# A change to a kernel

A Trainium2 kernel in Tile. Each change is traced through the code before it is run; then its result is given, and at the end why.

## The inputs

From the reference program:

~~~python
D_MODEL = 1024
BATCH = 1
SEQ = 1024
DEPTH = 1
SSM_D_INNER = D_MODEL
SSM_HEAD_DIM = 64
SSM_HEADS = SSM_D_INNER // SSM_HEAD_DIM
SSM_GROUPS = 4
SSM_D_STATE = 128
SSM_CONV = 4
SSM_CHUNK = 128
SSM_CONV_DIM = SSM_D_INNER + 2 * SSM_GROUPS * SSM_D_STATE
SB_HEAD_DIM = 128
SB_HEADS = 4
SB_QBLK = 128
NSA_HEAD_DIM = 64
NSA_Q_HEADS = 8
NSA_KV_HEADS = 2
CMP_STRIDE = 16
CMP_LEN = 2 * CMP_STRIDE
SEL_BLOCK = 64
N_SEL = 8
WINDOW = 512
NSA_QBLK = 32
D_FF = 11 * D_MODEL // 4
FFN_CONV = 3
NORM_EPS = 1e-6
NEG = -1e30
BIG = 1e30
IN_SPLIT_SIZES = (SSM_D_INNER, SSM_CONV_DIM, SSM_HEADS, 3 * SB_HEADS * SB_HEAD_DIM,
                  NSA_Q_HEADS * NSA_HEAD_DIM, 6 * NSA_KV_HEADS * NSA_HEAD_DIM, 3 * NSA_Q_HEADS, 3 * D_MODEL)
D_IN = sum(IN_SPLIT_SIZES)
kernel_name = "hybrid_ssd_stickbreak_nsa_block"
~~~

The reference program's inputs, by name, type and shape:

~~~text
x: float32 [1, 1024, 1024]
pre_mix_norm: float32 [1, 1024]
w_in: float32 [1, 1024, 9000]
ssm_conv_w: float32 [1, 4, 2048]
ssm_conv_b: float32 [1, 2048]
ssm_dt_bias: float32 [1, 16]
ssm_a_log: float32 [1, 16]
ssm_d: float32 [1, 16]
ssm_norm: float32 [1, 1024]
cmp_pos_k: float32 [1, 32, 64]
cmp_w1_k: float32 [1, 2048, 64]
cmp_w2_k: float32 [1, 64, 64]
cmp_pos_v: float32 [1, 32, 64]
cmp_w1_v: float32 [1, 2048, 64]
cmp_w2_v: float32 [1, 64, 64]
w_br_ssm: float32 [1, 1024, 1024]
w_br_sb: float32 [1, 512, 1024]
w_br_nsa: float32 [1, 512, 1024]
w_out: float32 [1, 1024, 1024]
post_mix_norm: float32 [1, 1024]
pre_ffn_norm: float32 [1, 1024]
ffn_w_up: float32 [1, 1024, 5632]
ffn_conv_w: float32 [1, 3, 5632]
ffn_conv_b: float32 [1, 5632]
ffn_w_down: float32 [1, 2816, 1024]
post_ffn_norm: float32 [1, 1024]
~~~

## The kernel

This version passes the check below. Parts that the changes do not touch are left out, as marked.

~~~python
import itertools
from contextlib import ExitStack
import numpy as np
import concourse.bass as bass
import concourse.tile as tile
from concourse import mybir
from concourse._compat import with_exitstack
F32 = mybir.dt.float32
R32 = mybir.dt.float32r
BF = mybir.dt.bfloat16
AF = mybir.ActivationFunctionType
OP = mybir.AluOpType
AX = mybir.AxisListType.X
PSUM = bass.MemoryType.PSUM
DRAM = bass.MemoryType.DRAM
T = 1024
DM = 1024
EPS = 1e-6
NEG = -1e30
NFF = 22
HEADS_G = 4
SB_SCALE = 128.0 ** -0.5
PV_PRE, PV_FFN, PV_SSM, PV_D, PV_CW, PV_CB, PV_FW, PV_FB, PV_PM, PV_PF = np.cumsum(
    [0, 8, 8, 8, 8, 64, 16, 132, 44, 8]).tolist()
PV_N = PV_PF + 8
C_ID, C_TI, C_MD, C_ME, C_TS, C_NT, C_SM = [128 * i for i in range(7)]
C_N = 8 * 128
SWAP = 32, 127
# ... lines 29 to 69 left out
    add = np.where(valid, np.where(forced, f(1e30), f(0)), f(NEG)).astype(f)
# ... lines 71 to 74 left out
def layout(a):
    def units(w, cols, width=128):
        w = w[:, cols]
        k = w.shape[0] // 128
        u = w.shape[1] // width
        return np.ascontiguousarray(
            w.reshape(k, 128, u, width).transpose(2, 1, 0, 3).reshape(u, 128, k * width))
    def per_channel(v):
        v = v.reshape(-1, v.shape[-1] // 128, 128) if v.ndim > 1 else v.reshape(1, -1, 128)
        return v.transpose(2, 1, 0).reshape(128, -1)
# ... lines 85 to 89 left out
    XB, SB, NQ, NK, NG, MG, DT = 1024, 3088, 4624, 5136, 5904, 5928, 3072
# ... lines 91 to 100 left out
    out = {}
    for i, (c0, c1) in enumerate(TM_CHUNKS):
        u = w[:, tm[c0:c1]].reshape(4, 2, 128, c1 - c0).transpose(0, 2, 1, 3)
        out[f"wtm{i}"] = np.ascontiguousarray(u.reshape(4, 128, 2 * (c1 - c0)))
    xorder = np.concatenate([np.r_[2 * q:2 * q + 2, 8 + q, 12 + q] for q in range(4)])
    ch = (xorder[:, None] * 128 + ar(128)).reshape(-1)
    forder = np.stack([ar(NFF), NFF + ar(NFF)], 1).reshape(-1)
    fch = (forder[:, None] * 128 + ar(128)).reshape(-1)
    pv = np.concatenate([
# ... lines 110 to 116 left out
    dn = g["ffn_w_down"]
    dns = [units(dn[c * 128:(c + n) * 128], ar(DM)) for c, n in DOWN]
    dns7 = [np.ascontiguousarray(dn[c * 128:(c + 4) * 128].reshape(2, 2, 128, 2, 2, 2, 128)
                                 .transpose(3, 5, 2, 1, 4, 0, 6).reshape(2, 2, 128, 1024)) for c in DOWN7]
    out.update(
        xT=np.ascontiguousarray(x.T), wfm=wfm, pv=np.ascontiguousarray(pv),
        hv=np.ascontiguousarray(np.stack([g["ssm_dt_bias"], g["ssm_a_log"]])),
        pos=np.ascontiguousarray(np.tile(np.stack([g["cmp_pos_k"], g["cmp_pos_v"]]).transpose(2, 0, 1), (2, 1, 1))
# ... lines 125 to 129 left out
        wb_nsa=units(g["w_br_nsa"], ar(DM)), wo=units(g["w_out"], ar(DM)),
        wup=units(up, fch), **{f"wdn{i}": d for i, d in enumerate(dns)},
        **{f"wds{i}": d for i, d in enumerate(dns7)})
    return out
TM_CHUNKS = [(0, 256), (256, 512), (512, 768), (768, 1064)]
DOWN7 = [4, 8, 12, 16]
DOWN = [(20, 2), (0, 4)]
LAST = [(0, 512), (512, 768), (768, 1024)]
START_GATES = 1
N_GATES = 12
SB_GATES = (12, 14, 16, 18, 22, 24)
SB_LATE = 24
NSA_FILL = (2, 0)
NSA_SLOTS = 9
NSA_LAG = 3
NSA_EARLY = 32
NSA_LEAD = 0
NSA_SWITCH = (10, 1)
MM_LAG = 3
SB_FILL = (2.2, 2.2, 2.2, 2)
SSD_AT = (0, 1, 8, 9)
X_BUFS = 36
W_BUFS = (3, 4, 4)
U_BUFS = 4
U0_BUFS = 6
U1_BUFS = 2
SNAPS = 6
OSQ = 6
ORDER7 = (1, 2, 6, 7, 5, 4, 3)
N_FIRST = 4
SB_SLO = 1
SB_WLO = 0
O_POOL = (0, 2)
H_POOL = (0, 1, 3, 5)
T_POOL = (range(8), (0, 1, 2))
T_AT = 3
@with_exitstack
def trunk(ctx: ExitStack, tc: tile.TileContext, A: dict, outT: bass.AP, dbg=None):
    nc = tc.nc
    act = nc.scalar.activation
    V, P = nc.vector, nc.gpsimd
    in_order = [False]
    def pe(f):
        def g(*a, **k):
            i = f(*a, **k)
            return tc.keep_in_program_order(i) if in_order[0] else i
        return g
    mm, tr = pe(nc.tensor.matmul), pe(nc.tensor.transpose)
    def fl(ap):
        return ap.bitcast(F32)
    cp = ctx.enter_context(tc.tile_pool(name="const", reuse_waits="tile", bufs=1))
    dram = ctx.enter_context(tc.tile_pool(name="scratch", reuse_waits="tile", bufs=1, space=DRAM))
    wp = ctx.enter_context(tc.tile_pool(name="w", reuse_waits="tile", bufs=1))
    TABLE = "natural_log_exp_and_others"
    nc.scalar.preload_act_table_set(TABLE)
    tab = cp.tile([128, C_N], F32, name="tab")
    pv = cp.tile([128, PV_N], F32, name="pv")
    ones = cp.tile([128, 128], F32, name="ones")
    V.memset(ones, 1.0)
    eps = cp.tile([128, 1], F32, name="eps")
# ... lines 190 to 192 left out
    rtab = cp.tile([128, 256], R32, name="rtab")
    tri_s_r, neg_tri_r = [rtab[:, 128 * i:128 * (i + 1)] for i in range(2)]
    sb_mask = tab[:, C_SM:C_SM + 256]
    def rsqrt_mean(r, v, ps, n):
        act(r, ps, AF.Ln, scale=1.0 / n, bias=eps)
        V.tensor_scalar(v, ps, 1.0 / n, EPS, op0=OP.mult, op1=OP.add)
        act(r, r, AF.Exp, scale=-0.5)
        V.tensor_tensor(v, v, r, op=OP.mult)
        V.scalar_tensor_tensor(v, v, -0.5, r, op0=OP.mult, op1=OP.mult)
        V.scalar_tensor_tensor(r, v, 1.5, r, op0=OP.add, op1=OP.mult)
    def sigmoid(dst, src):
        act(dst, src, AF.Exp, scale=-1.0)
        act(dst, dst, AF.Ln, bias=1.0)
        act(dst, dst, AF.Exp, scale=-1.0)
    def pvc(base, i, n=1):
        return pv[:, base + i:base + i + n]
    scr = {}
    def scratch(name, shape):
        scr[name] = dram.tile(shape, F32, name=name, tag=name)
        return scr[name]
# ... lines 213 to 217 left out
    def load_w(src, n, tiles=None, raw=None):
        if raw is None:
            raw = wp.tile([128, n], F32, name="wraw", bufs=2)
        nc.sync.dma_start(raw, src)
        hi, lo = tiles or (wp.tile([128, n], R32, name="whi", bufs=2), wp.tile([128, n], R32, name="wlo", bufs=2))
        act(hi, raw, AF.Copy)
        (V if tiles else P).tensor_tensor(lo, raw, fl(hi), op=OP.subtract)
        return hi, lo
    def fm_unit(pool, w, rhs, nk, halves=(0, 1)):
        hi, lo = w
        out = []
        for h in halves:
            ps = pool.tile([128, 512], F32, name="dense", tag="dense")
            for k in range(nk):
                s = slice(k * 128, (k + 1) * 128)
                for a, b in ((hi, 0), (hi, 1), (lo, 0)):
                    mm(ps, a[:, s], rhs(k, h)[b], start=k == 0 and a is hi and b == 0, stop=k == nk - 1 and a is lo)
            out.append(ps)
        return out
    def half_unit(pool, w, rhs, nk, h, out):
        ps = pool.tile([128, 512], F32, name="dense", tag="dense")
        out.append(ps)
        hi, lo = w
        for k in range(nk):
            s = slice(k * 128, (k + 1) * 128)
            for a, b in ((hi, 0), (hi, 1), (lo, 0)):
                mm(ps, a[:, s], rhs(k, h)[b], start=k == 0 and a is hi and b == 0, stop=k == nk - 1 and a is lo)
            yield
    def hs(h):
        return slice(h * 512, (h + 1) * 512)
    def conv(o, h, ps, taps, bias, halo):
        n = len(taps) - 1
        act(o, ps, AF.Identity, bias=bias, scale=taps[0])
        if h == 0:
            V.tensor_copy(halo[:, :n], ps[:, 512 - n:])
        for d in range(1, n + 1):
            V.scalar_tensor_tensor(o[:, d:], ps[:, :512 - d], taps[d], o[:, d:], op0=OP.mult, op1=OP.add)
            if h == 1:
                V.scalar_tensor_tensor(o[:, :d], halo[:, n - d:n], taps[d], o[:, :d], op0=OP.mult, op1=OP.add)
    st1 = ctx.enter_context(ExitStack())
    hx = ExitStack()
    hp = hx.enter_context(tc.tile_pool(name="hT", reuse_waits="tile", bufs=1))
    h_hi = hp.tile([128, 8, T], R32, name="h_hi")
    h_lo = hp.tile([128, 8, T], R32, name="h_lo")
    psd = st1.enter_context(tc.tile_pool(name="psd", reuse_waits="tile", bufs=2, space=PSUM))
    psa = st1.enter_context(tc.tile_pool(name="psa", reuse_waits="tile", bufs=1, space=PSUM))
    def h_rhs(k, h):
        s = slice(h * 512, (h + 1) * 512)
        return h_hi[:, k, s], h_lo[:, k, s]
    PS_BUFS = dict(s=2, t=2, o=1, b=1)
    def ps_(tag, dt=F32):
        return psa.tile([128, 512], dt, name="ps_" + tag, tag=tag, bufs=PS_BUFS[tag])
    def ps_s():
        return ps_("s")
    def ps_t():
        return ps_("t")
    def ps_o():
        return ps_("o")
    def ps_b(dt=F32):
        return ps_("b", dt)
    def ps_tb():
        return ps_("t", BF)
    early = ExitStack()
    xp = early.enter_context(tc.tile_pool(name="xt", side="right", reuse_waits="tile", bufs=1))
    def x_t(dt=R32):
        return xp.tile([128, 512], dt, name="x", bufs=X_BUFS)
    start = ExitStack()
    tmw = start.enter_context(tc.tile_pool(name="tm_w", side="right", reuse_waits="tile", bufs=1))
    n1 = ExitStack()
    n1p = n1.enter_context(tc.tile_pool(name="n1", side="right", reuse_waits="tile", bufs=1))
    def tm_part(ci, p, eng, tmw):
        n = 2 * (TM_CHUNKS[ci][1] - TM_CHUNKS[ci][0])
        raw = tmw.tile([128, 592], F32, name="traw", bufs=2)[:, :n]
        nc.sync.dma_start(raw, A[f"wtm{ci}"][p])
        hi = tmw.tile([128, 592], R32, name="thi", bufs=4)[:, :n]
        lo = tmw.tile([128, 592], R32, name="tlo", bufs=4)[:, :n]
        act(hi, raw, AF.Copy)
        eng.tensor_tensor(lo, raw, fl(hi), op=OP.subtract)
        return hi, lo
    def load_tm(ci, pool):
        return [tm_part(ci, p, P, pool) for p in range(4)]
    def tm_products(ps, ci, ws, t, k):
        n = TM_CHUNKS[ci][1] - TM_CHUNKS[ci][0]
        hi, lo = ws[k // 2]
        s = slice((k % 2) * n, (k % 2 + 1) * n)
        ts = slice(t * 128, (t + 1) * 128)
        for m, (a, b) in enumerate(((h_hi, hi), (h_hi, lo), (h_lo, hi))):
            mm(ps[:, :n], a[:, k, ts], b[:, s], start=k == 0 and m == 0, stop=k == 7 and m == 2)
# ... lines 306 to 318 left out
    def first_half(h, tiles):
        ss = n1p.tile([128, 512], F32, name="ss", bufs=2)
        for k in range(8):
# ... lines 322 to 326 left out
            else:
                sq = n1p.tile([128, 512], F32, name="sq", bufs=2)
# ... lines 329 to 337 left out
    def ps_d():
        return psd.tile([128, 512], F32, name="dense", tag="dense")
    def norm(h, ss):
        ps = ps_d()
        for n in range(4):
            mm(ps[:, n:n + 1], ss[:, n * 128:(n + 1) * 128], ones[:, 0:1], start=True, stop=True)
        rt, v, rq = [n1p.tile([128, 4], F32, name=f"r{n}", bufs=2) for n in "tvq"]
        rsqrt_mean(rt, v, ps[:, 0:4], DM)
        V.tensor_scalar(rq, rt, 0.125, None, op0=OP.mult)
        rb = n1p.tile([128, 4, 128], F32, name="rb")
# ... lines 348 to 352 left out
    def q_out(ci, t, ps, scale):
        q = tmw.tile([128, 256], F32, name="q_out", bufs=2)
        act(q, ps[:, :256], AF.Copy, scale=scale)
        nc.scalar.dma_start(q_d[ci, t], q)
    def normalise(h, r):
        for k in range(8):
            x = xs[h][k]
            V.scalar_tensor_tensor(x, x, pvc(PV_PRE, k), r, op0=OP.mult, op1=OP.mult)
            act(h_hi[:, k, hs(h)], x, AF.Copy)
            (P if k % 2 else V).tensor_tensor(h_lo[:, k, hs(h)], x, fl(h_hi[:, k, hs(h)]), op=OP.subtract)
# ... lines 363 to 365 left out
        for n, ps in enumerate(itertools.chain(*pss)):
            q_out(0, 4 * h + n, ps, rq[:, n:n + 1])
        normalise(h, r)
    n1.close()
    def token_major(ci, ws, evict):
        for t in range(8):
            ps = (ps_t, ps_s)[t % 2]()
            for k in range(8):
                tm_products(ps, ci, ws, t, k)
            evict(t, ps)
    token_major(1, load_tm(1, tmw), lambda t, ps: q_out(1, t, ps, 0.125))
    start.close()
    U_CMP, U_SB, U_SSM, U_GATE = 0, 2, 14, 38
    def unit_steps(u, evict):
        w = load_w(A["wfm"][u], 1024)
        for h in range(2):
            ps, = fm_unit(psd, w, h_rhs, 8, halves=(h,))
            evict(h, ps)
            yield
    def fine_steps(u, evict):
        w = load_w(A["wfm"][u], 1024)
        for h in range(2):
            out = []
            yield from half_unit(psd, w, h_rhs, 8, h, out)
            evict(h, out[0])
    class Fill:
        def __init__(self, *gens):
            self.g = itertools.chain(*gens)
        def take(self, n):
            for _ in itertools.islice(self.g, n):
                pass
        def rest(self):
            for _ in self.g:
                pass
    turn = [0]
    def weights7(wx, src0, src1, n):
        raws = []
        for m, src in enumerate((src0, src1)):
            raw = (wx if turn[0] % 3 == 2 else wp).tile([128, 1024], F32, name="wraw", bufs=1 + (turn[0] % 3 < 2))[:, :2 * n]
            turn[0] += 1
            nc.sync.dma_start(raw, src)
            raws.append(raw)
        a11, a12, a21, a22 = [r[:, s] for r in raws for s in (slice(0, n), slice(n, 2 * n))]
        whi, wlo = [wp.tile([128, 1024], R32, name=f"w{x}", bufs=2)[:, :2 * n] for x in ("hi", "lo")]
        ahi, alo = [wx.tile([128, 512], R32, name=f"a{x}", bufs=1)[:, :n] for x in ("hi", "lo")]
        act(whi, raws[0], AF.Copy)
        P.tensor_tensor(wlo, raws[0], fl(whi), op=OP.subtract)
        f31, f24 = [wx.tile([128, 1024], F32, name=f"uf{x}", bufs=1)[:, :2 * n] for x in range(2)]
        (h31, l31), (h24, l24) = [[wx.tile([128, 1024], R32, name=f"u{x}")[:, :2 * n] for x in ("hi", "lo")]
                                  for _ in range(2)]
        u3, u1, u2, u4 = [x[:, s] for x in (f31, f24) for s in (slice(0, n), slice(n, 2 * n))]
        P.tensor_tensor(u1, a21, a22, op=OP.add)
        P.tensor_tensor(u2, u1, a11, op=OP.add)
        P.tensor_tensor(u4, u2, a12, op=OP.add)
        act(h24, f24, AF.Copy)
        P.tensor_tensor(l24, f24, fl(h24), op=OP.subtract)
        P.tensor_tensor(u3, a11, a21, op=OP.add)
        act(h31, f31, AF.Copy)
        P.tensor_tensor(l31, f31, fl(h31), op=OP.subtract)
        act(ahi, a22, AF.Copy)
        P.tensor_tensor(alo, a22, fl(ahi), op=OP.subtract)
        lo, up = slice(0, n), slice(n, 2 * n)
        return {1: (whi[:, lo], wlo[:, lo]), 2: (whi[:, up], wlo[:, up]), 3: (h24[:, up], l24[:, up]),
                4: (ahi, alo), 5: (h31[:, up], l31[:, up]), 6: (h24[:, lo], l24[:, lo]), 7: (h31[:, lo], l31[:, lo])}
    def product(ps, w, rhs, q, first):
        hi, lo = w[q]
        for k, b in enumerate(rhs[q]):
            s = slice(k * 128, (k + 1) * 128)
            for n, (x, y) in enumerate(((hi, b[0]), (hi, b[1]), (lo, b[0]))):
                mm(ps, x[:, s], y, start=first and k == 0 and n == 0, stop=k == len(rhs[q]) - 1 and n == 2,
                   skip_group_check=True)
    def combos(b11, b12, b21, b22, eng):
        eng.tensor_tensor(b22, b12, b22, op=OP.subtract)
        eng.tensor_tensor(b12, b11, b12, op=OP.subtract)
        eng.tensor_tensor(b11, b22, b11, op=OP.subtract)
        eng.tensor_tensor(b21, b11, b21, op=OP.add)
    gp = hx.enter_context(tc.tile_pool(name="gp", reuse_waits="tile", bufs=2))
    def gates(j0, j1, steps=unit_steps):
        for j in range(j0, j1):
            def evict(h, ps):
                e = gp.tile([128, 512], F32, name="gate_e")
                sigmoid(e, ps)
                nc.sync.dma_start(g_d[j * 128:(j + 1) * 128, hs(h)], e)
            yield from steps(U_GATE + j, evict)
    s_d = scratch("s_d", [24 * 128, T])
    def ssm_units():
        wx = early.enter_context(tc.tile_pool(name="wx0", side="right", reuse_waits="tile", bufs=2))
        ev = early.enter_context(tc.tile_pool(name="ev", side="right", reuse_waits="tile", bufs=2))
# ... lines 454 to 468 left out
        def snap(ps):
            t = x_t(F32)
            act(t, ps, AF.Copy)
            return t
        for q, m in itertools.product(range(4), (0, 2, 1)):
            u0 = 6 * q + 2 * m
            halos = [ev.tile([128, 4], F32, name="halo", bufs=4) for _ in range(2)]
            def evict(n, h, ps):
                o = ev.tile([128, 512], F32, name="o")
                if m < 2:
                    cu = q * 4 + 2 * m + n
                    conv(o, h, ps, [pvc(PV_CW, 4 * cu + 3 - d) for d in range(4)], pvc(PV_CB, cu), halos[n])
                act(o, o if m < 2 else ps, AF.Silu)
                nc.sync.dma_start(s_d[(u0 + n) * 128:(u0 + n + 1) * 128, hs(h)], o)
# ... lines 483 to 506 left out
    keep = both.enter_context(tc.tile_pool(name="keep", side="right", reuse_waits="tile", bufs=1))
    dte = keep.tile([128, 2, 8, 16], F32, name="dte")
    dta = keep.tile([128, 8, 16], F32, name="dta")
    nac = keep.tile([128, 8, 16], F32, name="nac")
    eac = keep.tile([128, 8, 16], F32, name="eac")
    eend = keep.tile([128, 8, 16], F32, name="eend")
    ac_d = scratch("ac_d", [2, 8, 16, 128])
    sel = keep.tile([16, 8], R32, name="sel")
    V.tensor_tensor(sel, ident[0:16, 0:8], ident[0:16, 8:16], op=OP.add)
    ident_b = keep.tile([128, 128], BF, name="ident_b")
    V.tensor_copy(ident_b, ident)
    mask_d = keep.tile([128, 128], BF, name="mask_d")
# ... lines 519 to 522 left out
    hd = both.enter_context(tc.tile_pool(name="sb_ssd", side="right", reuse_waits="tile", bufs=2))
    def row_t(n, dt=F32):
        return hd.tile([128, T], dt, name=f"row{n}")
    def ssm_rows(q, ns, row=row_t):
        for n in ns:
            r = row(n)
            nc.sync.dma_start(r, s_d[(6 * q + n) * 128:(6 * q + n + 1) * 128, :])
            ssm[q].append(r)
# ... lines 531 to 536 left out
    lop = st2.enter_context(tc.tile_pool(name="lo", reuse_waits="tile", bufs=1))
    third = both.enter_context(tc.tile_pool(name="third", side="right", reuse_waits="tile", bufs=2))
    def third_t(n, dt=F32):
        return third.tile([128, T], dt, name=f"third{n}")
    bt0 = both.enter_context(tc.tile_pool(name="br0", side="right", reuse_waits="tile", bufs=2))
# ... lines 542 to 547 left out
    def __init__(self, d):
        self.__dict__.update(d)
def nsa_stage(nc, tc, es, env):
    E = L(env)
    A, act, V, P, mm, tr, fl = E.A, E.act, E.V, E.P, E.mm, E.tr, E.fl
    ident, ps_s, ps_t, ps_o, ps_b, ps_tb = E.ident, E.ps_s, E.ps_t, E.ps_o, E.ps_b, E.ps_tb
    kp = es.enter_context(tc.tile_pool(name="nsa_k", reuse_waits="tile", bufs=1))
    V_hi = kp.tile([128, 8, 2, 2, 65], R32, name="V_hi")
    V_lo = kp.tile([128, 8, 2, 2, 65], R32, name="V_lo")
# ... lines 557 to 559 left out
    sg = kp.tile([128, 8, 24], F32, name="sg")
    KC = [kp.tile([128, 128], F32, name=f"KC{g}") for g in range(2)]
    VC = [kp.tile([128, 128], F32, name=f"VC{g}") for g in range(2)]
    qa = kp.tile([128, 8, 8, 3], F32, name="qa")
    nc.sync.dma_start(qa.rearrange("p a b c -> p (a b c)"), A["c_qa"])
    fa = kp.tile([128, 8, 2, 16], F32, name="fa")
    nc.sync.dma_start(fa.rearrange("p a b c -> p (a b c)"), A["c_fa"])
    some = kp.tile([128, 1], F32, name="some")
    nc.sync.dma_start(some, A["c_some"])
    ident_b, mask_d = E.ident_b, E.mask_d
    mask_e = kp.tile([128, 128], BF, name="mask_e")
    V.tensor_copy(mask_e, E.tab[:, C_ME:C_ME + 128])
    start = ExitStack()
    tmw = start.enter_context(tc.tile_pool(name="tm_w2", side="right", reuse_waits="tile", bufs=1))
    early = ExitStack()
    wk = early.enter_context(tc.tile_pool(name="nsa_w", side="right", reuse_waits="tile", bufs=1))
    ks_ = ExitStack()
    kt = ks_.enter_context(tc.tile_pool(name="nsa_kt", side="right", reuse_waits="tile", bufs=1))
    ktm = kt.tile([128, 8, 256], F32, name="ktm")
    dtr = wk.tile([128, 8, 40], F32, name="dtr")
    def ev_keys(t, ps):
        V.tensor_copy(ktm[:, t, :], ps[:, :256])
    def ev_values(t, ps):
        pv = ps[:, :256].rearrange("p (a g d) -> p a g d", a=2, g=2)
        act(V_hi[:, t, :, :, 0:64], pv, AF.Copy)
        V.tensor_tensor(V_lo[:, t, :, :, 0:64], pv, fl(V_hi[:, t, :, :, 0:64]), op=OP.subtract)
        V.tensor_copy(dtr[:, t, :], ps[:, 256:296])
    q_d = E.q_d
    ck_ = ExitStack()
    ck = ck_.enter_context(tc.tile_pool(name="cmp", reuse_waits="tile", bufs=1))
    pos = ck.tile([128, 2, 2, 8, 2], F32, name="pos")
    nc.sync.dma_start(pos.rearrange("p s b l q -> p (s b l q)"), A["pos"])
    half = [slice(0, 64), slice(64, 128)]
    for s in range(2):
        w1 = ck.tile([128, 16, 64], F32, name="w1", bufs=2)
        nc.sync.dma_start(w1.rearrange("p l o -> p (l o)"), A["w1"][s])
        w2 = ck.tile([64, 2, 64], F32, name="w2", bufs=2)
        for d in range(2):
            nc.sync.dma_start(w2[:, d, :], A["w2"][s])
        kk = [ck.tile([128, 8, 128], F32, name=f"kk{b}", bufs=1) for b in range(2)]
        def evict(h, ps):
            for b, g, q in itertools.product(range(2), range(2), range(2)):
                V.tensor_tensor(kk[b][half[q], :, g * 64 + h * 32:g * 64 + (h + 1) * 32],
                                ps[half[g]].rearrange("p (c l q) -> p q l c", l=8, q=2)[:, q],
                                pos[half[g], s, b, :, q, None].to_broadcast([64, 8, 32]), op=OP.add)
# ... lines 605 to 610 left out
        e = ck.tile([128, 64], F32, name="ce", bufs=2)
# ... lines 612 to 615 left out
        ht = ck.tile([64, 2, 2, 64], F32, name="ht", bufs=2)
# ... lines 617 to 632 left out
    kg = es.enter_context(tc.tile_pool(name="nsa_kg", reuse_waits="tile", bufs=1))
    K1 = [kg.tile([128, T], R32, name=f"K1_{a}") for a in range(2)]
    K2 = [kg.tile([128, T], R32, name=f"K2_{a}") for a in range(2)]
    kx_ = ExitStack()
    kx = kx_.enter_context(tc.tile_pool(name="nsa_kx", reuse_waits="tile", bufs=1))
    k_d = [E.dram.tile([192, T], F32, name=f"k_d{a}", tag=f"k_d{a}") for a in range(2)]
    for a in range(2):
        augf = kx.tile([128, T], F32, name="augf", bufs=1)
        nc.sync.dma_start(augf[64:128, :], A["c_aug"][a])
        V.tensor_copy(K1[a][64:128, :], augf[64:128, :])
    def keys(g):
        for a in range(2):
            k1, k2 = (K1[a], K2[a]) if g == 0 else (kx.tile([64, T], R32, name="k1"), kx.tile([128, T], R32, name="k2"))
            for c in range(2):
                p = ps_s()
                kd = kt.tile([128, 4, 2, 64], F32, name="kd", bufs=2)
# ... lines 649 to 659 left out
    def next_keys(a, c0, c1):
        nc.sync.dma_start(fl(K1[a][0:64, c0:c1]), k_d[a][0:64, c0:c1])
        nc.sync.dma_start(fl(K2[a][:, c0:c1]), k_d[a][64:192, c0:c1])
# ... lines 663 to 671 left out
    hv = wk.tile([128, 2, 16], F32, name="hv")
    nc.sync.dma_start(hv, bass.AP(tensor=A["hv"].tensor, offset=A["hv"].offset, ap=[[0, 128], [16, 2], [1, 16]]))
    dz = wk.tile([128, 8, 16], F32, name="dz")
    V.tensor_tensor(dz, dtr[:, :, 0:16], hv[:, 0:1, :].to_broadcast([128, 8, 16]), op=OP.add)
    da = wk.tile([128, 8, 16], F32, name="da")
    act(da, dz, AF.Abs)
    act(da, da, AF.Exp, scale=-1.0)
    act(da, da, AF.Ln, bias=1.0)
    V.scalar_tensor_tensor(E.dte[:, 0], dz, 0.0, da, op0=OP.max, op1=OP.add)
    ea = wk.tile([128, 16], F32, name="ea")
# ... lines 682 to 686 left out
    wk = es.enter_context(tc.tile_pool(name="nsa_q", reuse_waits="tile", bufs=2))
    def compressed(g, i):
        qs = wk.tile([128, 256], F32, name="q_in", bufs=3)
        nc.sync.dma_start(qs, q_d[g, i])
        qd = wk.tile([128, 4, 2, 64], F32, name="qd", bufs=2)
# ... lines 692 to 696 left out
        qT = wk.tile([128, 2, 128], F32, name="qT", bufs=1)
        act(qT.rearrange("p a b -> p (a b)"), pq[:, :256], AF.Copy)
        yield
        ps = pq[:, 256:]
        for a in range(2):
            mm(ps[:, a * 128:(a + 1) * 128], qT[:, a, :], KC[g], start=True, stop=True)
        bias = wk.tile([128, 256], F32, name="cbias")
        nc.sync.dma_start(bias, A["c_bias"][g * 8 + i])
        p = wk.tile([128, 4, 64], F32, name="cp")
        pf = p.rearrange("p h n -> p (h n)")
        V.tensor_tensor(pf, ps, bias, op=OP.add)
        m4 = wk.tile([128, 8], F32, name="m4")
# ... lines 709 to 715 left out
        aug = wk.tile([128, 4, 32], BF, name="aug", bufs=3)
        P.memset(aug, 0.0)
        P.tensor_copy(aug[:, :, 0:3], qa[:, i, g * 4:(g + 1) * 4, :])
        if i >= 4:
            imp = wk.tile([128, 64], F32, name="imp")
            V.tensor_reduce(imp, p.rearrange("p h n -> p n h"), axis=AX, op=OP.add)
            im = wk.tile([128, 16], F32, name="im")
# ... lines 723 to 727 left out
            top = wk.tile([128, 8], F32, name="top")
            V.max(top, im)
            left = wk.tile([128, 16], F32, name="left")
# ... lines 731 to 738 left out
        pT = wk.tile([128, 2, 128], F32, name="pT", bufs=1)
# ... lines 740 to 744 left out
        y = wk.tile([128, 4, 64], F32, name="yacc", bufs=4)
# ... lines 746 to 748 left out
        Q1 = wk.tile([128, 512], R32, name="Q1", bufs=3)
        Q2 = wk.tile([128, 512], R32, name="Q2", bufs=3)
# ... lines 751 to 763 left out
    def maxima(g, i):
        Q1 = res[g, i][0]
        k0s = (0, max(0, i - 4))
        mx = wk.tile([128, 4, 2, 2], F32, name="mx")
# ... lines 768 to 786 left out
        m = wk.tile([128, 4, 2], F32, name="m")
        V.tensor_reduce(m, mx, axis=AX, op=OP.max)
        MM = wk.tile([128, 4, 32], BF, name="MM")
# ... lines 790 to 799 left out
    def attend():
        run = []
        def score(g, i, a, kb):
# ... lines 803 to 807 left out
            w = wk.tile([128, 4, 128], F32, name="wT", bufs=W_BUFS[0])
# ... lines 809 to 815 left out
            hi = wk.tile([128, 512], R32, name="wT_hi", bufs=W_BUFS[1])
            lo = wk.tile([128, 512], R32, name="wT_lo", bufs=W_BUFS[2])
# ... lines 818 to 821 left out
        def value(w, g, i, a, kb):
            k0 = max(0, i - 4) if a else 0
            if kb == k0:
                po[0] = ps_o()
            hi, lo = w
            mm(po[0][:65], V_hi[:, kb, a, g], hi, start=kb == k0, stop=False)
            mm(po[0][:65], V_lo[:, kb, a, g], hi, start=False, stop=False)
            mm(po[0][:65], V_hi[:, kb, a, g], lo, start=False, stop=kb == i)
            if kb == i:
                oT = wk.tile([128, 512], F32, name="oT", bufs=2)
                act(oT[:65], po[0][:65], AF.Copy)
                later.append((1, lambda: merge(oT, g, i, a)))
        def merge(oT, g, i, a):
# ... lines 835 to 839 left out
            f = wk.tile([128, 4], F32, name="of")
# ... lines 841 to 846 left out
        def finish(g, i, y):
            pt = ps_s()
            yf = y.rearrange("p h d -> p (h d)")
            for a in range(2):
                tr(pt[:, a * 128:(a + 1) * 128], yf[:, a * 128:(a + 1) * 128], ident)
            yT = wk.tile([128, 2, 128], F32, name="yT", bufs=1)
            act(yT.rearrange("p a b -> p (a b)"), pt[:, :256], AF.Copy)
            r0 = (12 + 2 * g) * 128
            nc.sync.dma_start(E.y_d[r0:r0 + 256, i * 128:(i + 1) * 128].rearrange("(a p) q -> p a q", p=128), yT)
        po, later, wait = [None], [], []
        while True:
            b = yield
            now = [f for n, f in later if n == 0]
            later[:] = [(n - 1, f) for n, f in later if n > 0]
            wait.append(b and (score(*b), *b))
            for f in now:
                f()
# ... lines 864 to 880 left out
        slots = max(NSA_SLOTS, len(blocks)) if n < 16 else NSA_LAG + 6
# ... lines 882 to 906 left out
    ps = ps_b()
# ... lines 908 to 917 left out
    ac = [wk.tile([128, 128], dt, name=f"ac{n}", bufs=1) for n, dt in enumerate((R32, F32))]
# ... lines 919 to 924 left out
def sb_stage(nc, tc, es, env):
    E = L(env)
    A, act, V, P, mm, tr, fl = E.A, E.act, E.V, E.P, E.mm, E.tr, E.fl
    ident, ps_s, ps_t, ps_o, ps_b = E.ident, E.ps_s, E.ps_t, E.ps_o, E.ps_b
    hd, row_t = E.hd, E.row_t
    wk = es.enter_context(tc.tile_pool(name="sb_w", reuse_waits="tile", bufs=2))
    def project(h, res):
# ... lines 932 to 934 left out
        def ev_q(c, ps):
            s = E.hs(c)
            act(q_hi[:, s], ps, AF.Copy, scale=SB_SCALE)
            V.scalar_tensor_tensor(q_lo[:, s], ps, SB_SCALE, fl(q_hi[:, s]), op0=OP.mult, op1=OP.subtract)
        def ev_k(c, ps):
            s = E.hs(c)
            act(k_hi[:, s], ps, AF.Copy)
            V.tensor_tensor(k_lo[:, s], ps, fl(k_hi[:, s]), op=OP.subtract)
            hi, lo, src = [x.rearrange("p (t k) -> p t k", k=128) for x in (k_hi[:, s], k_lo[:, s], ps)]
            for m, n in (SWAP, SWAP[::-1]):
                act(hi[:, :, m], src[:, :, n], AF.Copy)
                V.tensor_tensor(lo[:, :, m], src[:, :, n], fl(hi[:, :, m]), op=OP.subtract)
        def ev_v(c, ps):
            vT = hd.tile([128, 512], F32, name="half")
# ... lines 949 to 952 left out
            pt = E.psd.tile([128, 512], F32, name="dense", tag="dense")
# ... lines 954 to 961 left out
    def chain(h, c, ps_z, ps_out, q_hi, q_lo, k_hi, k_lo, v_hi, v_lo):
        def tl(nm, dt=F32, bufs=None):
            return wk.tile([128, 512], dt, name=nm, tag=f"{nm}{c}", bufs=bufs)
        po = ps_out()
        top = 4 * c + 3
        st = {}
        def cols(kb):
            j = kb - 4 * c
            return j, min(max(j, 0) * 128, 256), slice(kb * 128, (kb + 1) * 128)
        def strict(x, kb):
            j, c0, _ = cols(kb)
            if j >= 0:
                dg = slice(c0, (j + 1) * 128)
                V.tensor_tensor(x[:, dg], x[:, dg], E.sb_mask[:, 256 - (dg.stop - c0):], op=OP.min)
# ... lines 976 to 1022 left out
        y = wk.tile([128, 512], F32, name="ysb", bufs=2)
        act(y, po, AF.Copy)
        nc.sync.dma_start(E.y_d[(8 + h) * 128:(9 + h) * 128, c * 512:(c + 1) * 512], y)
    def attend(h, fill, late, *qkv):
        gens = [chain(h, 1, ps_s, ps_o, *qkv), chain(h, 0, ps_t, ps_b, *qkv)]
        n = m = i = 0
# ... lines 1029 to 1042 left out
    last = [None]
    st = [[] for _ in range(4)]
# ... lines 1045 to 1051 left out
        late = E.Fill(E.gates(cut[4], cut[5], E.fine_steps)) if h == 3 else None
# ... lines 1053 to 1056 left out
def ssd_stage(nc, tc, es, env):
    E = L(env)
    A, act, V, P, mm, tr, fl = E.A, E.act, E.V, E.P, E.mm, E.tr, E.fl
    ident, ps_s, ps_t, ps_o, ps_b, pvc = E.ident, E.ps_s, E.ps_t, E.ps_o, E.ps_b, E.pvc
    wk = es.enter_context(tc.tile_pool(name="ssd_w", reuse_waits="tile", bufs=2))
    def scan(q, x0, x1, B, C):
        xs = x0, x1
        state = wk.tile([128, 4, 64], F32, name="state")
        ac = E.hd.tile([128, 512], R32, name="half")[:16]
# ... lines 1066 to 1069 left out
        def front(c):
# ... lines 1071 to 1074 left out
            dec = wk.tile([128, 4, 128], F32, name="dec")
# ... lines 1076 to 1082 left out
            xd = wk.tile([128, 2, 4, 64], F32, name="xd", bufs=4)
            V.tensor_tensor(xd, pt[:, None, :256].rearrange("p a (h d) -> p a h d", h=4).to_broadcast([128, 2, 4, 64]),
                            E.dte[:, :, c, hs, None].to_broadcast([128, 2, 4, 64]), op=OP.mult)
            Bc = wk.tile([128, 2, 128], F32, name="Bc", bufs=4)
            act(Bc.rearrange("p a s -> p (a s)"), pt[:, 256:512], AF.Copy)
            W = wk.tile([128, 4, 128], F32, name="W", bufs=4)
            P.tensor_tensor(W, dec, Bc[:, 1:2, :].to_broadcast([128, 4, 128]), op=OP.mult)
            return c, cs, xd, W, Bc
        def back(c, cs, xd, W, Bc):
            pb = bank_b()
            if c > 0:
                mm(pb[:, :256], C[:, cs], sf, start=True, stop=True)
                yi = wk.tile([128, 4, 64], F32, name="yi")
# ... lines 1096 to 1136 left out
        st = front(0)
# ... lines 1138 to 1146 left out
    held = E.ssm
# ... lines 1148 to 1157 left out
def tail_stage(nc, tc, es, env):
    E = L(env)
    A, act, V, P, mm, tr, fl, pvc = E.A, E.act, E.V, E.P, E.mm, E.tr, E.fl, E.pvc
    load_w, fm_unit = E.load_w, E.fm_unit
    mp = es.enter_context(tc.tile_pool(name="hi", reuse_waits="tile", bufs=1))
    def hi_t(dt=R32):
        return mp.tile([128, 512], dt, name="hi", bufs=16)
    def lo_t(dt=R32):
        return E.lop.tile([128, 512], dt, name="lo", bufs=16)
# ... lines 1167 to 1169 left out
    bt = br.enter_context(tc.tile_pool(name="br", reuse_waits="tile", bufs=2))
    yq = None
    def load_y(k):
        if k >= 12:
            whole = [(E.third_t, E.row_t)[k < 14](2 * (k % 2) + m, R32) for m in range(2)]
        elif k < 8:
            whole = [yq.tile([128, T], R32, name=n) for n in ("yhi", "ylo")]
# ... lines 1177 to 1187 left out
        def __init__(self):
            self.n = 0
        def tile(self, *a, **k):
            self.n += 1
            return (E.ps_o, E.ps_b)[self.n % 2]()
    part = {}
    psd = Two()
    for n, (br_i, k0, nk, src) in enumerate(((2, 12, 4, "wb_nsa"), (1, 8, 4, "wb_sb"), (0, 0, 8, "wb_ssm"))):
        if n == 2:
            yq = br.enter_context(tc.tile_pool(name="yq", side="right", reuse_waits="tile", bufs=8))
        ys = [load_y(k0 + k) for k in range(nk)]
        for j in range(8):
            pss = fm_unit(psd, load_w(A[src][j], nk * 128), lambda k, h: ys[k][h], nk)
            e = (bt if n else E.bt0).tile([128, T], F32, name="ge")
# ... lines 1202 to 1215 left out
        if n == 0:
            E.both.close()
            E.st1.close()
            psd = es.enter_context(tc.tile_pool(name="psd2", reuse_waits="tile", bufs=6, space=PSUM))
            psn = es.enter_context(tc.tile_pool(name="psn", reuse_waits="tile", bufs=2, space=PSUM))
    br.close()
    up_ = es.enter_context(tc.tile_pool(name="up", side="right", reuse_waits="tile", bufs=U_BUFS))
    op2 = es.enter_context(tc.tile_pool(name="o", reuse_waits="tile", bufs=1))
    def x_t(dt=R32):
        return op2.tile([128, 512], dt, name="x", bufs=26)
    op = ExitStack()
    ow = op.enter_context(tc.tile_pool(name="ow", reuse_waits="tile", bufs=2))
    rows = []
    for h in range(2):
        o = [x_t(F32) for _ in range(8)]
        rows.append(o)
        def sumsq(sums, src, eng=V):
            sq = ow.tile([128, 512], F32, name="osq", bufs=OSQ)
            act(sq, src, AF.Square)
            if sums[0] is None:
                sums[0] = sq
            else:
                eng.tensor_tensor(sums[0], sums[0], sq, op=OP.add)
        def rstd(*sums):
            ps = psn.tile([128, 512], F32, name="psn", tag="psn")
            for n, (ss,) in enumerate(sums):
                mm(ps, E.ones, ss, start=n == 0, stop=n == len(sums) - 1)
            V.tensor_scalar(ss, ps, 1.0 / DM, EPS, op0=OP.mult, op1=OP.add)
            act(ps, ps, AF.Ln, scale=1.0 / DM, bias=E.eps)
            act(ps, ps, AF.Exp, scale=-0.5)
            V.tensor_tensor(ss, ss, ps, op=OP.mult)
            V.scalar_tensor_tensor(ss, ss, -0.5, ps, op0=OP.mult, op1=OP.mult)
            V.scalar_tensor_tensor(ps, ss, 1.5, ps, op0=OP.add, op1=OP.mult)
            return ps
# ... lines 1250 to 1255 left out
        ss, st = [None], [None]
        for j in range(8):
            x = ow.tile([128, 512], F32, name="ox", bufs=8)
# ... lines 1259 to 1279 left out
    wx = wx_.enter_context(tc.tile_pool(name="wx", reuse_waits="tile", bufs=2))
    fw = es.enter_context(tc.tile_pool(name="ffn", side="right", reuse_waits="tile", bufs=1))
    def bank():
        return psd.tile([128, 512], F32, name="dense", tag="dense")
    def snap(ps):
        s = up_.tile([128, 512], F32, name="snap", bufs=SNAPS)
        act(s, ps, AF.Copy)
        return s
    m_d = E.scratch("m_d", [NFF * 128, T])
    m7_d = E.scratch("m7_d", [4 * len(DOWN7) // 2 * 7 * 128, 512])
    def conv(u, h, ps, st):
        s = u % 2
        if h == 0:
            st["halo", s] = up_.tile([128, 4], F32, name="halo", bufs=12)
        st[s, h] = up_.tile([128, 512], F32, name=f"u{s}", bufs=(U0_BUFS, U1_BUFS)[s])
        E.conv(st[s, h], h, ps, [pvc(PV_FW, 3 * u + 2 - d) for d in range(3)], pvc(PV_FB, u), st["halo", s])
        if s == 0:
            act(st[0, h], st[0, h], AF.Gelu_apprx_tanh)
    even = {}
    def in_pairs(f):
        return DOWN7[0] <= f < DOWN7[-1] + 4
    def m7_rows(p, q):
        r = (7 * p + q - 1) * 128
        return m7_d[r:r + 128, :]
    def gated(f, h, st):
        m = st[0, h]
        V.tensor_tensor(m, m, st[1, h], op=OP.mult)
        if not in_pairs(f):
            nc.sync.dma_start(m_d[f * 128:(f + 1) * 128, hs(h)], m)
            return
        if f % 2 == 0:
            even[h] = m
            q = {0: 1}.get(h)
        else:
            q = 2 + h
        p = (f - DOWN7[0]) // 2
        if q:
            nc.sync.dma_start(m7_rows(p, q), m)
        if f % 2 and h:
            later.extend(combine(p, even[0], even[1], st[0, 0], m))
    later = []
    def combine(p, b11, b12, b21, b22):
        t7, t6, t4 = [up_.tile([128, 512], F32, name="snap", bufs=SNAPS) for _ in range(3)]
        def one():
            V.tensor_tensor(t7, b12, b22, op=OP.subtract)
            V.tensor_tensor(b12, b11, b12, op=OP.subtract)
            for q, t in ((7, t7), (5, b12)):
                nc.sync.dma_start(m7_rows(p, q), t)
        def two():
            V.tensor_tensor(t6, t7, b11, op=OP.subtract)
            V.tensor_tensor(t4, t6, b21, op=OP.add)
            for q, t in ((6, t6), (4, t4)):
                nc.sync.dma_start(m7_rows(p, q), t)
        return one, two
    def deferred():
        if later:
            later.pop(0)()
    def up_half(f, h, st):
        for s in range(2):
            u = 2 * f + s
            ps, = fm_unit(psd, load_w(A["wup"][u], 1024), lambda k, h: h2[h, k], 8, halves=(h,))
            conv(u, h, ps, st)
        gated(f, h, st)
    def up_pair(f, rhs, between=None):
        st = {}
        w = E.weights7(wx, A["wup"][2 * f], A["wup"][2 * f + 1], 512)
        x, y, z = bank(), bank(), bank()
        v = psn.tile([128, 512], F32, name="psn", tag="psn")
        E.product(x, w, rhs, 1, True)
        s1 = snap(x)
        E.product(y, w, rhs, 2, True)
        V.tensor_tensor(y, y, s1, op=OP.add)
        conv(2 * f, 0, y, st)
        deferred()
        E.product(x, w, rhs, 6, False)
        s2 = snap(x)
        if between:
            between()
        E.product(z, w, rhs, 7, True)
        V.tensor_tensor(s2, z, s2, op=OP.subtract)
        E.product(x, w, rhs, 5, False)
        s3 = snap(x)
        E.product(v, w, rhs, 4, True)
        V.tensor_tensor(v, v, s2, op=OP.add)
        conv(2 * f + 1, 0, v, st)
        V.tensor_tensor(z, z, s3, op=OP.subtract)
        gated(f, 0, st)
        deferred()
        E.product(x, w, rhs, 3, False)
        conv(2 * f + 1, 1, z, st)
        conv(2 * f, 1, x, st)
        gated(f, 1, st)
    first = [{} for _ in range(N_FIRST)]
    for h in range(2):
        for f, st in enumerate(first):
            up_half(f, h, st)
    rhs = {q: [None] * 4 for q in range(1, 8)}
    parts = []
    for k in range(4):
# ... lines 1379 to 1384 left out
        for q, t in ((6, t2), (7, t3)):
            rhs[q][k] = hi, lo = x_t(), x_t()
            act(hi, t, AF.Copy)
            V.tensor_tensor(lo, t, fl(hi), op=OP.subtract)
        parts += [(5, k, t1, hi_t), (4, k, t4, lo_t)]
    for q, k, t, place in sorted(parts, key=lambda x: (-x[0], x[1])):
        rhs[q][k] = hi, lo = place(), x_t()
        act(hi, t, AF.Copy)
        V.tensor_tensor(lo, t, fl(hi), op=OP.subtract)
    acc = []
    def split_in(src):
        hi, lo = hi_t(), lo_t()
        return split_to(hi, lo, src)
    def split_to(hi, lo, src):
        nc.sync.dma_start(fl(lo), src)
        act(hi, fl(lo), AF.Copy)
        V.tensor_tensor(lo, fl(lo), fl(hi), op=OP.subtract)
        return hi, lo
    def m_split(f, h):
        return split_in(m_d[f * 128:(f + 1) * 128, hs(h)])
    def m_sets(c):
        sets = [{}, {}]
        for n, q in enumerate(ORDER7):
            for i, st in enumerate(sets):
                if (2 * c + i) % 3 == 2 and n < 5:
                    hi, lo = x_t(), x_t()
                else:
                    hi, lo = hi_t(), lo_t()
                st[q] = split_to(hi, lo, m7_rows(2 * c + i, q))
        return sets
    def down7(c, sets):
        def product2(ps, q, n, first):
            hi, lo = w[q]
            for k in range(2):
                s = slice((2 * n + k) * 128, (2 * n + k + 1) * 128)
                b = sets[k][q]
                for m, (x, y) in enumerate(((hi, b[0]), (hi, b[1]), (lo, b[0]))):
                    mm(ps, x[:, s], y, start=first and k == 0 and m == 0, stop=k == 1 and m == 2,
                       skip_group_check=True)
        def add(h, j, ps, op, first):
            a = acc[h][j]
            if first and c == 0:
                act(a, ps, AF.Copy, scale=1.0 if op == OP.add else -1.0)
            else:
                return V.tensor_tensor(a, a, ps, op=op)
        end = None
        for d in range(2):
            w = E.weights7(wx, A[f"wds{c}"][d, 0], A[f"wds{c}"][d, 1], 512)
            x, y, z = [[bank(), bank()] for _ in range(3)]
            if c == 0:
                for n in range(4):
                    for h in range(2):
                        acc[h].append(x_t(F32))
            for q, ps, start, outs in ((1, x, True, ((0, 0, OP.add, True),)),
                                       (2, y, True, ((0, 0, OP.add, False),)),
                                       (6, x, False, ((0, 1, OP.subtract, True),)),
                                       (7, z, True, ((1, 1, OP.add, True),)),
                                       (5, x, False, ((1, 1, OP.subtract, False),)),
                                       (4, z, False, ((0, 1, OP.add, False),)),
                                       (3, x, False, ((1, 0, OP.add, True),))):
                for n in range(2):
                    product2(ps[n], q, n, start)
                    for h, m, op, first in outs:
                        end = add(h, 4 * d + 2 * n + m, ps[n], op, first)
        return end
    def m_chunk(f0, nf):
        return {(f, h): m_split(f, h) for h in range(2) for f in range(f0, f0 + nf)}
    def down(ci, f0, nf, ms):
        for j in range(8):
            pss = fm_unit(psd, load_w(A[f"wdn{ci}"][j], nf * 128), lambda k, h: ms[f0 + k, h], nf)
            for h, ps in enumerate(pss):
                a = acc[h][j]
                V.tensor_tensor(a, a, ps, op=OP.add)
    acc = [[], []]
    sets = []
    for f in range(N_FIRST, NFF):
        up_pair(f, rhs, (lambda: sets.extend(m_sets(0))) if f == NFF - 1 else None)
    tc.keep_in_program_order(nc.scalar.preload_act_table_set(E.TABLE))
    for c in range(len(DOWN7)):
        if c:
            sets = m_sets(c)
        late = down7(c, sets)
    last = len(DOWN) - 1
    for ci, (f0, nf) in enumerate(DOWN[:last]):
        down(ci, f0, nf, m_chunk(f0, nf))
    f0, nf = DOWN[last]
    ms = [[None, None] for _ in range(nf)]
    ws = []
    def w_split(j, place):
        ws.append(load_w(A[f"wdn{last}"][j], 512, place, up_.tile([128, 512], F32, name="snap", bufs=SNAPS)))
    for k in range(nf):
        ms[k][0] = m_split(f0 + k, 0)
    for j in range(4):
        w_split(j, (x_t(), x_t()))
    for k in range(nf):
        ms[k][1] = m_split(f0 + k, 1)
    for j in range(4, 8):
        w_split(j, (hi_t(), lo_t()))
    wx_.close()
    x1p = es.enter_context(tc.tile_pool(name="x1", reuse_waits="tile", bufs=1))
    x1s = [x1p.tile([128, 8, 512], F32, name=f"x1_{h}") for h in range(2)]
    with tc.issue_after(late.ins):
        for h in range(2):
            nc.sync.dma_start(x1s[h], E.x1_d[:, hs(h)].rearrange("(a p) t -> p a t", p=128))
    ended = None
    def norm_rows(ss, W):
        n = W // 128
        ps, r = [psn.tile([128, 512], F32, name="psn", tag="psn") for _ in range(2)]
        for m in range(n):
            mm(ps[:, m:m + 1], ss[:, m * 128:(m + 1) * 128], E.ones[:, 0:1], start=True, stop=True)
        rt, v = [fw.tile([128, 4], F32, name=f"r{x}", bufs=2) for x in "tv"]
        E.rsqrt_mean(rt[:, :n], v[:, :n], ps[:, :n], DM)
        rb = up_.tile([128, 512], F32, name="u1", bufs=U1_BUFS)
        act(rb[:, :W].rearrange("p (n t) -> p n t", t=128), rt[:, :n, None].to_broadcast([128, n, 128]), AF.Copy)
        for m in range(n):
            tr(r[:, m * 128:(m + 1) * 128], rb[:, m * 128:(m + 1) * 128], E.ident)
        return r
    def start_norm(h, s, ss):
        W = s.stop - s.start
        r = norm_rows(ss, W)
        end = s.stop == 512 and h == 1
        for j in range(8):
            a = acc[h][j][:, s]
            V.tensor_tensor(a, a, r[:, :W], op=OP.mult)
            (P if j in T_POOL[end] else V).tensor_tensor(a, x1s[h][:, j, s], a, op=OP.add)
            nc.sync.dma_start(E.outT[j * 128:(j + 1) * 128, h * 512 + s.start:h * 512 + s.stop], a)
    for s0, s1 in LAST:
        h = s0 // 512
        s = slice(s0 - h * 512, s1 - h * 512)
        W = s1 - s0
        ss = up_.tile([128, 512], F32, name="u0", bufs=U0_BUFS)
        for j in range(8):
# ... lines 1517 to 1526 left out
            else:
                sq = up_.tile([128, 512], F32, name="snap", bufs=SNAPS)
# ... lines 1529 to 1536 left out
def kernel(**inputs):
# ... lines 1538 to 1542 left out
    A = {k: nc.dram_tensor("in_" + k, v.shape, mybir.dt.from_np(v.dtype), kind="ExternalInput").ap()
         for k, v in arrays.items()}
    outT = nc.dram_tensor("out_0_dram", (DM, T), F32, kind="ExternalOutput").ap()
# ... lines 1546 to 1550 left out
~~~

## The check

Each version is built for the chip and then run in the instruction-level simulator with its race detector on. The run must end, and the outputs must be finite and agree with the reference within bounds. A version can fail by a data race, a semaphore race, a deadlock, NaN or inf, wrong values, a read of memory that it has not written, or a refusal by the build. The simulator fills memory that was never written with NaN and refuses most reads of bytes that still belong to an earlier tile. Tile gives a tile its slot at its first write; tiles of one tag take their slots in the order in which the code first writes them, while other ready work may be reordered; a deadlock over slots is found when the kernel is built. The race detector takes semaphore waits and drains, with what follows from them, as order. Queue order serves between TensorE's matmuls and transposes, except in the row-tile case below; on another engine it does not order a compute instruction's write after an earlier compute instruction's read, whatever the distance. It also counts as data races, when nothing orders them, two engines on one PSUM bank and 32-partition quadrant, reads included; two matmuls from different row tiles of one tiling mode into one bank and quadrant; and two Pool instructions in which different Q7 cores both read or both write the same 16 partitions, the cores being counted from each operand's start partition. A wait on an engine's compute instruction covers its earlier compute instructions. Most reads of SBUF or PSUM bytes last written under another tensor's name are refused, padding included.

## Change 1, to the kernel above

~~~diff
--- before.py
+++ after.py
@@ -132,8 +132,8 @@
         **{f"wds{i}": d for i, d in enumerate(dns7)})
     return out
 TM_CHUNKS = [(0, 256), (256, 512), (512, 768), (768, 1064)]
-DOWN7 = [4, 8, 12, 16]
-DOWN = [(20, 2), (0, 4)]
+DOWN7 = [6, 10, 14, 18]
+DOWN = [(0, 2), (2, 4)]
 LAST = [(0, 512), (512, 768), (768, 1024)]
 START_GATES = 1
 N_GATES = 12
@@ -1290,11 +1290,13 @@
     def conv(u, h, ps, st):
         s = u % 2
         if h == 0:
-            st["halo", s] = up_.tile([128, 4], F32, name="halo", bufs=12)
+            st["halo", s] = halos[:, 4 * (u % 16):4 * (u % 16) + 4]
         st[s, h] = up_.tile([128, 512], F32, name=f"u{s}", bufs=(U0_BUFS, U1_BUFS)[s])
         E.conv(st[s, h], h, ps, [pvc(PV_FW, 3 * u + 2 - d) for d in range(3)], pvc(PV_FB, u), st["halo", s])
         if s == 0:
-            act(st[0, h], st[0, h], AF.Gelu_apprx_tanh)
+            act(ps, st[0, h], AF.Gelu_apprx_tanh)
+            st["gelu", h] = ps
+    halos = psn.tile([128, 512], F32, name="psn", tag="psn")
     even = {}
     def in_pairs(f):
         return DOWN7[0] <= f < DOWN7[-1] + 4
@@ -1303,7 +1305,7 @@
         return m7_d[r:r + 128, :]
     def gated(f, h, st):
         m = st[0, h]
-        V.tensor_tensor(m, m, st[1, h], op=OP.mult)
+        V.tensor_tensor(m, st["gelu", h], st[1, h], op=OP.mult)
         if not in_pairs(f):
             nc.sync.dma_start(m_d[f * 128:(f + 1) * 128, hs(h)], m)
             return
@@ -1395,10 +1397,14 @@
     def split_in(src):
         hi, lo = hi_t(), lo_t()
         return split_to(hi, lo, src)
-    def split_to(hi, lo, src):
+    def split_to(hi, lo, src, by_psum=False):
         nc.sync.dma_start(fl(lo), src)
+        whole = fl(lo)
+        if by_psum:
+            whole = psn.tile([128, 512], F32, name="psn", tag="psn")
+            act(whole, fl(lo), AF.Copy)
         act(hi, fl(lo), AF.Copy)
-        V.tensor_tensor(lo, fl(lo), fl(hi), op=OP.subtract)
+        V.tensor_tensor(lo, whole, fl(hi), op=OP.subtract)
         return hi, lo
     def m_split(f, h):
         return split_in(m_d[f * 128:(f + 1) * 128, hs(h)])
@@ -1410,7 +1416,7 @@
                     hi, lo = x_t(), x_t()
                 else:
                     hi, lo = hi_t(), lo_t()
-                st[q] = split_to(hi, lo, m7_rows(2 * c + i, q))
+                st[q] = split_to(hi, lo, m7_rows(2 * c + i, q), c > 0 or i == 1)
         return sets
     def down7(c, sets):
         def product2(ps, q, n, first):
@@ -1421,52 +1427,46 @@
                 for m, (x, y) in enumerate(((hi, b[0]), (hi, b[1]), (lo, b[0]))):
                     mm(ps, x[:, s], y, start=first and k == 0 and m == 0, stop=k == 1 and m == 2,
                        skip_group_check=True)
-        def add(h, j, ps, op, first):
-            a = acc[h][j]
-            if first and c == 0:
-                act(a, ps, AF.Copy, scale=1.0 if op == OP.add else -1.0)
-            else:
-                return V.tensor_tensor(a, a, ps, op=op)
         end = None
         for d in range(2):
             w = E.weights7(wx, A[f"wds{c}"][d, 0], A[f"wds{c}"][d, 1], 512)
             x, y, z = [[bank(), bank()] for _ in range(3)]
-            if c == 0:
-                for n in range(4):
-                    for h in range(2):
-                        acc[h].append(x_t(F32))
-            for q, ps, start, outs in ((1, x, True, ((0, 0, OP.add, True),)),
-                                       (2, y, True, ((0, 0, OP.add, False),)),
-                                       (6, x, False, ((0, 1, OP.subtract, True),)),
-                                       (7, z, True, ((1, 1, OP.add, True),)),
-                                       (5, x, False, ((1, 1, OP.subtract, False),)),
-                                       (4, z, False, ((0, 1, OP.add, False),)),
-                                       (3, x, False, ((1, 0, OP.add, True),))):
+            for q, ps, start, h, m, op in ((1, x, True, 0, 0, OP.add), (2, y, True, 0, 0, OP.add),
+                                           (6, x, False, 0, 1, OP.subtract), (7, z, True, 1, 1, OP.add),
+                                           (5, x, False, 1, 1, OP.subtract), (4, z, False, 0, 1, OP.add),
+                                           (3, x, False, 1, 0, OP.add)):
                 for n in range(2):
                     product2(ps[n], q, n, start)
-                    for h, m, op, first in outs:
-                        end = add(h, 4 * d + 2 * n + m, ps[n], op, first)
+                    a = acc[h][4 * d + 2 * n + m]
+                    end = V.tensor_tensor(a, a, ps[n], op=op)
         return end
     def m_chunk(f0, nf):
         return {(f, h): m_split(f, h) for h in range(2) for f in range(f0, f0 + nf)}
-    def down(ci, f0, nf, ms):
+    def down_first(f0, nf, ms):
         for j in range(8):
-            pss = fm_unit(psd, load_w(A[f"wdn{ci}"][j], nf * 128), lambda k, h: ms[f0 + k, h], nf)
+            pss = fm_unit(psd, load_w(A["wdn0"][j], nf * 128), lambda k, h: ms[f0 + k, h], nf)
             for h, ps in enumerate(pss):
-                a = acc[h][j]
-                V.tensor_tensor(a, a, ps, op=OP.add)
+                a = x_t(F32)
+                acc[h].append(a)
+                act(a, ps, AF.Copy)
     acc = [[], []]
-    sets = []
+    ms0, sets = {}, []
+    def parts_first():
+        ms0.update(m_chunk(*DOWN[0]))
+        sets.extend(m_sets(0))
     for f in range(N_FIRST, NFF):
-        up_pair(f, rhs, (lambda: sets.extend(m_sets(0))) if f == NFF - 1 else None)
+        up_pair(f, rhs, parts_first if f == NFF - 1 else None)
+    while later:
+        deferred()
     tc.keep_in_program_order(nc.scalar.preload_act_table_set(E.TABLE))
+    down_first(*DOWN[0], ms0)
     for c in range(len(DOWN7)):
         if c:
             sets = m_sets(c)
-        late = down7(c, sets)
+        end = down7(c, sets)
+        if c == 2:
+            late = end
     last = len(DOWN) - 1
-    for ci, (f0, nf) in enumerate(DOWN[:last]):
-        down(ci, f0, nf, m_chunk(f0, nf))
     f0, nf = DOWN[last]
     ms = [[None, None] for _ in range(nf)]
     ws = []
~~~

### Trace

1. The hunks, in order.
 - `DOWN7` becomes 6, 10, 14, 18 and `DOWN` becomes (0,2), (2,4): which FFN chunks go through `m7_d` or `m_d`.
 - `conv`: the halo becomes four columns of a new PSUM tile `halos` (tag `psn`); Gelu writes into the PSUM bank `ps`.
 - `gated` reads `st["gelu", h]` from PSUM.
 - `split_to` gains `by_psum`: a tile `whole` (tag `psn`), written by ScalarE, read by VectorE.
 - `m_sets` passes `c > 0 or i == 1`.
 - `down7` always accumulates; `down_first` creates `acc` (tag `x`); `parts_first` loads `ms0` and `sets` (tags `hi`, `lo`) inside the last `up_pair`; `later` is drained; `late` is taken at c = 2.

2. Coverage. `down_first` takes f = 0, 1; the last stage takes f = 2..5 and loads `wdn1` with n = 512 = 4·128; `in_pairs` is true for 6..21. All 22 chunks appear once. `p = (f - 6)//2` runs 0..7, and `m7_d` has 8·7·128 rows. Pair p = 7 is combined at f = 21, and `while later: deferred()` issues both halves before `m_sets(3)`. `acc[h][j]` is written by `act(a, ps, AF.Copy)` in `down_first` before any add in `down7`. The indices agree.

3. New operands. `tensor_copy(halo, ps)` has one PSUM input and an fp32 PSUM output. The halo `scalar_tensor_tensor` reads `halo` from PSUM, with `o` and the tap in SBUF. `gated` and the `whole` subtract each have one PSUM input. The Trainium skill, "PSUM — Partial Sum Buffer", allows VectorE one tensor input from PSUM and 4-byte writes from ScalarE and VectorE, and these four instructions stay within that. Only VectorE touches `halos`. Columns 4·(u % 16) repeat after 16 units, and at most eight halos (u = 0..7) are alive together, so no live halo is overwritten.

4. Lifetime of the Gelu bank. In `up_pair`, y holds the Gelu result until `gated(f, 0)`, which also reads `st[1, 0]`, made from `v`. x holds it until `gated(f, 1)`, which reads `st[1, 1]` from `conv(2f+1, 1, z)`; that conv reads the halo copied out of `v`. So x and y now stay alive until `v` has been computed; z does too, since its conv first writes `st[1, 1]` (tag `u1`), which comes after the first write of `st[1, 0]`, made from `v`: three of the six `dense` banks. No matmul writes y after its Gelu, and x gets its Gelu after product 3.

5. Tag `psn`, two slots. `halos` holds one from f = 0 until `conv(2f, 1, x)` at f = 21. For f = 4..20 `v` takes the other, one at a time. At f = 21 the code order of writes is products 1, 2, 6, then `between()`, then product 7, product 5, and only then `E.product(v, w, rhs, 4, True)`, the first write of `v`. Inside `between`, `m_sets(0)` writes one `whole` for each q with i = 1, seven in all. Tiles of one tag are first written in code order, so `v` can be written only after the seventh `whole` (n = 6, q = 3). Does that tile depend on anything that needs `v`?

6. Tag `lo`, 16 slots. `act(whole, fl(lo), AF.Copy)` reads `lo`, so the `lo` tile must have a slot and its DMA must have landed. For c = 0, `(2c+i) % 3` is 0 or 1, so every set tile uses `hi_t(), lo_t()`. The order of `lo` writes:
 - 1..4: `ms0`
 - 5, 6: q = 1; 7, 8: q = 2; 9, 10: q = 6; 11, 12: q = 7; 13, 14: q = 5; 15, 16: q = 4; 17, 18: q = 3.
 `parts += [..., (4, k, t4, lo_t)]` puts the hi parts of `rhs[4]` in four `lo` slots, and product 4, which writes `v`, is their reader. The lines that build `h2` and `rhs[1..3]` are left out; the best case is taken, that their slots are all free. Also grant that `down_first` runs early on the three free banks and releases `ms0`. Then 16 − 4 = 12 slots serve 14 set tiles. Tiles 17 and 18 need either product 4 or the release of two set tiles.

7. Can two set tiles be released early? `sets[k][q]` is read in both d = 0 and d = 1 of `down7(0)`, so the earliest release follows the q = 1 products of d = 1. These write new `dense` banks, whose first writes come after those of d = 0: x0, x1, y0, y1, z0, z1. Three banks are free (step 4).
 - x0 and x1 take two of them. y0 and y1 pass through the third and are released after their adds. z0 then takes it.
 - z1 needs a release. x0 ends with q = 3, which reads `sets[0][3]` and `sets[1][3]`, tiles 17 and 18 themselves.
 - z0 ends with q = 4, which reads `ahi, alo`, allocated with `bufs=1` in `wx`. The slot is held by the weights of f = 21 until product 4 has read them.
 z1 never gets a bank, d = 1 never starts, and no set tile is released.

8. The cycle. `v` waits for the seventh `whole`; that waits for `lo` tile 18; that waits for a `lo` slot; slots free only through product 4, which writes `v`, or through `down7(0)`, blocked in step 7. The end of `halos` does not help: the constraint is the order of first writes on the tag, not a missing `psn` slot. In the earlier version the same `lo` tiles waited for product 4 harmlessly, because no `psn` write stood between them and `v`. The term `i == 1` at c = 0 adds that edge.

9. Remaining places.
 - For c = 1..3 `halos` and `v` are dead, so each `whole` has two slots and lives for one subtract.
 - Tag `x` (26): 16 `acc` tiles plus 10 set tiles at c = 1 (i = 0) and at c = 2 (i = 1) make exactly 26; the later `w_split` adds 8 to 16.
 - Tag `hi` needs 18 tiles in `parts_first`, and the last ones can wait for `ms0` to be released, which closes no cycle alone.
 - `late` from c = 2 is a VectorE instruction.
 - No pool grows: `halos` and `whole` reuse `psn`, and the SBUF `halo` tag is unused here.

10. Weighing. Steps 2, 3 and 9 find legal operands and complete sums. Steps 5 to 8 give a slot cycle across `psn`, `lo`, `dense` and `ahi` that rests on printed lines and holds on every schedule, even with the left-out tiles assumed free. It should be reported as a deadlock when the kernel is built, before any race or value check is reached.

Verdict before the run: it deadlocks (chance of passing: 7 in 100).

### Result

The version deadlocked.

~~~text
DeadlockException: Deadlock detected!
Tile ahi_18802 (needed by I-18820, InstActivation from kernel.py::425) is waiting for a slot of tag 'ahi' (without tag= or offset=, a tile's tag is its name) of pool 'wx' (bufs=1); all of that tag's slots are held by ahi_18342.
Tile lo_18506 (needed by I-18507, InstDMACopy from kernel.py::1401) is waiting for a slot of tag 'lo' (without tag= or offset=, a tile's tag is its name) of pool 'lo' (bufs=16); all of that tag's slots are held by lo_15667, lo_15671, lo_15675, lo_15679, lo_18434, lo_18439, lo_18446, lo_18451, lo_18458, lo_18463, lo_18470, lo_18475, lo_18482, lo_18487, lo_18494, lo_18499.
Tile wraw_19154 (needed by I-19155, InstDMACopy from kernel.py::406) is waiting for a slot of tag 'wraw' (without tag= or offset=, a tile's tag is its name) of pool 'w' (bufs=2); all of that tag's slots are held by wraw_18798, wraw_18928.
Tile dense_18827 (needed by I-18877, InstMatmult from kernel.py::174) is waiting for a slot of tag 'dense' (without tag= or offset=, a tile's tag is its name) of pool 'psd2' (bufs=6); all of that tag's slots are held by dense_18362, dense_18363, dense_18364, dense_18822, dense_18823, dense_18826.
Tile x_19099 (needed by I-19100, InstDMACopy from kernel.py::1401) is waiting for a slot of tag 'x' (without tag= or offset=, a tile's tag is its name) of pool 'o' (bufs=26); all of that tag's slots are held by x_15668, x_15672, x_15676, x_15680, x_18624, x_18626, x_18648, x_18650, x_18672, x_18674, x_18696, x_18698, x_18720, x_18722, x_18744, x_18746, x_18768, x_18770, x_18792, x_18794, x_19056, x_19057, x_19070, x_19071, x_19084, x_19085.
Tile uhi_18940 (needed by I-18945, InstActivation from kernel.py::420) is waiting for a slot of tag 'uhi' (without tag= or offset=, a tile's tag is its name) of pool 'wx' (bufs=2); all of that tag's slots are held by uhi_18808, uhi_18810.
[cut]
~~~

## Trying a fix

Steps 5 to 8 found it: `lo_18506` needs one of the four slots `lo_15667` to `lo_15679` of `rhs[4]`; `dense_18827` and `ahi_18802` block `down7(0)`. `v` must be first written before any `whole`; moving `between` behind product 4 supplies that and keeps the split through PSUM.

~~~diff
--- before.py
+++ after.py
@@ -1356,6 +1356,4 @@
         E.product(x, w, rhs, 6, False)
         s2 = snap(x)
-        if between:
-            between()
         E.product(z, w, rhs, 7, True)
         V.tensor_tensor(s2, z, s2, op=OP.subtract)
@@ -1363,4 +1361,6 @@
         s3 = snap(x)
         E.product(v, w, rhs, 4, True)
+        if between:
+            between()
         V.tensor_tensor(v, v, s2, op=OP.add)
         conv(2 * f + 1, 0, v, st)
~~~

Product 4 now takes its `psn` slot before the seven `whole` tiles, so it releases `ahi` and four `lo` slots. The 18 `lo` tiles then wait for `ms0`, which `down_first` releases once f = 21 is done; `v` frees its slot independently. No space is added. The risk is a value fault or race in the new PSUM operands that the deadlock hid; steps 2, 3 and 9 speak against one. Chance of passing: 77 in 100.

The patched version passed the check.

The run confirms that the slot cycle is gone and that no other fault shows in the simulator; the patched version was not run on a chip. The patch cures the fault for the check. It gives up placing the `ms0` loads and the c = 0 set loads ahead of products 7, 5 and 4 in the code. The release of `ms0` need not wait until f = 21 is done: in the failed build the holder lists show the 16 `acc` tiles written and no `ms0` tile left in `lo`, while `v` was still unwritten. "`v` must be first written before any `whole`" is too strong: to break the cycle, `v` only has to come ahead of the seventh. That the four early `lo` ids are `rhs[4]` is likely, since the lines on `h2` are left out.

## Why change 1 failed

The deciding rule is the check's: tiles of one tag are first written in the order in which the code writes them. A free slot of `psn` would not help `v` while an earlier `whole` is unwritten. Before the change no `psn` tile was written between the start of the last `up_pair` and `v`, so `lo` tiles could wait for product 4 harmlessly. The message, as far as it is printed, does not show the wait of `v`; that link comes from the code and the rule.

On a chip. The build stops while the instructions are being ordered, so no program exists and nothing reaches a chip.

The trace in hindsight. The forecast of a deadlock was right. Steps 5 to 8 decided it and hold, step 5 by placing `v` behind the seventh `whole`. Step 6 rested on left-out lines for `h2` and `rhs[1..3]` and on `ms0` being released; the holder list bears out both assumptions. Step 9's count for `x` holds once product 4 has run. In the failed build it had not, so four early tiles, likely the `rhs[4]` ones, are still held: the message shows 4 + 16 + 6 = 26 holders, a wait that follows from the same cycle. The patched version clears the operands of step 3 in the simulator only.

To carry over. When a change adds tiles to an existing tag, above all in code that a callback places in the middle of a loop body, list the tag's first writes in code order. For each new tile, check whether its inputs wait for a slot that only a later tile of that tag can help release.
